# A change to a kernel

A Trainium2 kernel in raw Bass. Each change is traced through the code before it is run; then its result is given, and at the end why.

## The inputs

From the reference program:

~~~python
D_MODEL = 1024
BATCH = 1
SEQ = 512
DEPTH = 2
N_A_LAYERS = DEPTH // 2
N_B_LAYERS = DEPTH - N_A_LAYERS
D_FF = ((8 * D_MODEL // 3 + 255) // 256) * 256
N_FFN_PER_LAYER = 2
POOL_WINDOWS = (2, 4, 8, 16)
POOL_GROUPS = len(POOL_WINDOWS)
POOL_GROUP_DIM = D_MODEL // POOL_GROUPS
ATTN_GROUPS = ((128, 1), (512, 4), (2048, 16))
N_ATTN_GROUPS = len(ATTN_GROUPS)
HEAD_DIM = 64
HEADS_PER_GROUP = D_MODEL // (2 * HEAD_DIM)
QKV_WIDTH = N_ATTN_GROUPS * HEADS_PER_GROUP * HEAD_DIM
O_WIDTH = HEADS_PER_GROUP * HEAD_DIM
ROPE_THETA = 10000.0
N_NORMS_PER_LAYER = 6
RMS_EPS = 1e-6
NEG_BIG = -1e30
CTX_LEN = 256
GRID_W = 64
N_MIXERS = 4
GROUP_W = D_MODEL // N_MIXERS
D_MIX = GROUP_W * N_MIXERS
HG_DK = 64
HG_DV = 64
HG_HEADS = GROUP_W // HG_DV
HG_CHUNK = 64
GA_HEADS = GROUP_W // HEAD_DIM
GA_KV = GA_HEADS // 2
DF_V = 64
DF_QK = DF_V // 2
DF_HEADS = GROUP_W // DF_V
WN_HEADS = GROUP_W // HEAD_DIM
WN_KV = WN_HEADS // 2
WINDOW = 128
Q_BLOCK = 128
LN_EPS = 1e-5
def setup_inputs(seed=0):
    out = dict(first_inputs(seed))
    for name, value in second_inputs(seed + 1).items():
        if name != "x":
            out[name + "_2"] = value
    return out
def setup_inputs(seed=0):
    import zlib
    import numpy as np
    out = dict(_drawn_inputs(seed))
    spreads = {}
    factors = {'ctx_2': 8.0,
     'c_ctx_2': 4.564,
     'b_ada_2': 7.286,
     'hg_lb_logits_2': 8.0,
     'hg_norm_g_2': 8.0,
     'ga_q_norm_g_2': 8.0,
     'ga_k_norm_g_2': 8.0,
     'df_lambda_2': 8.0,
     'df_subln_g_2': 8.0,
     'wn_sink_2': 8.0}
    for name, (base, spread) in spreads.items():
        noise = np.random.default_rng([zlib.crc32(name.encode()), seed]).standard_normal(out[name].shape)
        drawn = base * np.exp(spread * noise) if base else spread * noise
        out[name] = __import__('jax').numpy.asarray(drawn.astype(out[name].dtype))
    for name, factor in factors.items():
        out[name] = (out[name] * factor).astype(out[name].dtype)
    return out
~~~

## The kernel

This version passes the check below. Parts that the changes do not touch are left out, as marked.

~~~python
import math
from contextlib import ExitStack, nullcontext
import numpy as np
import concourse.bass as bass
from concourse import mybir
from concourse.alu_op_type import AluOpType as ALU
F32 = mybir.dt.float32
F32R = mybir.dt.float32r
BF16 = mybir.dt.bfloat16
I32 = mybir.dt.int32
ACT = mybir.ActivationFunctionType
AX = mybir.AxisListType
P = 128
D = 1024
KC = D // P
SEQ, CTX = 512, 256
TOK = SEQ + CTX
# ... lines 18 to 22 left out
NEG = -1e30
HEAD = 64
# ... lines 25 to 36 left out
FOUR = 4 * P
# ... lines 38 to 44 left out
PAR_AT, _at = {}, 0
for _n, _w in PAR_WIDTHS.items():
    PAR_AT[_n] = _at
    _at += _w
NPAR = _at
# ... lines 50 to 57 left out
MASKS = ("ident", "g0diag", "g0prev", "g1diag", "g1off", "g2diag", "g2off", "wprev", "wnext", "blk32")
# ... lines 59 to 70 left out
        first = (d // 32) % 2 == 0
# ... lines 72 to 83 left out
        first = ((p // h) % 2 == 0)[:, None]
# ... lines 85 to 88 left out
    bias = lambda ok: np.where(ok, 0.0, NEG)
# ... lines 90 to 97 left out
    masks = np.concatenate([m[n] for n in MASKS], 1)
# ... lines 99 to 105 left out
ATTENDS = (("global", 0), ("global", 1), ("diff", 0), ("diff", 1), ("window", 0), ("window", 1))
FIRST_TILES = ("kq", "q", "qk", "qk", "qk", "q")
LATER_TILES = ("vg", "g", "vg", "vg", "vg", "g")
ATTEND_FILLS = [[(w, a) for w in LATER_TILES[a]] + [(w, a + 1) for w in "".join(FIRST_TILES[a + 1:a + 2])] for a in range(len(ATTENDS))]
ATTEND_TILES = [(w, 0) for w in FIRST_TILES[0]] + [t for f in ATTEND_FILLS for t in f]
Q_AT = (5, 6, 7, 6, 7, "e0")
K_AT = (4, 4, 5, "e0", "e1", "e1")
# ... lines 113 to 116 left out
        for part in FF_PARTS:
# ... lines 118 to 131 left out
        for hp in range(A_HEADS // 2):
# ... lines 133 to 140 left out
        for hp in range(2):
            for c in (0, 22, 4, 2, 6):
                w(c + hp)
        for what, a in ATTEND_TILES:
# ... lines 145 to 158 left out
    for layer in range(DEPTH):
# ... lines 160 to 166 left out
    at = lambda b: [LOADED[first + 4 * b + j] for j in range(4)]
    b = 0
    while b < blocks:
        e, step = b + 1, None
# ... lines 171 to 202 left out
def lay_out_parameters(a):
    fm = lambda v: v.reshape(-1, P).T
    both = lambda v: np.concatenate([v, v], 1).T
    every = lambda v: np.broadcast_to(v.reshape(1, -1), (P, v.size))
    cc = np.stack([a["c_2"][0], a["c_ctx_2"]]).reshape(2, KC, P).transpose(2, 1, 0).reshape(P, -1)
    parts = {
# ... lines 209 to 216 left out
    units = []
# ... lines 218 to 224 left out
def score_units(a, layer):
    kind, units = ATTENDS[a][0], []
    for i in range(NQ if layer < DEPTH - 1 else LQ):
        runs, masks = [(0, 0, SEQ), (SEQ, SEQ, CTX)], []
        if i >= LQ:
            runs = [(0, SEQ, CTX)]
        elif kind == "window":
            near = [j for j in range(i - 1, i + 2) if 0 <= j < LQ]
            runs = [(0, SEQ, CTX)]
            for b, j in enumerate(near):
                at = CTX + b * P
                if runs[-1][1] + runs[-1][2] == j * P and at % 512:
                    runs[-1] = (*runs[-1][:2], runs[-1][2] + P)
                else:
                    runs.append((at, j * P, P))
                if j != i:
                    masks.append((at, "wprev" if j < i else "wnext"))
        n = sum(r[2] for r in runs)
        if kind == "diff":
            for h in range(2):
                units.append(dict(i=i, lanes=[(HEAD * h + HEAD // 2 * m, HEAD // 2, h) for m in range(2)], runs=runs, masks=masks, n=n))
        else:
            units.append(dict(i=i, lanes=[(HEAD * h, HEAD, h) for h in range(2)], runs=runs, masks=masks, n=n))
    return units
def value_groups(a, layer):
    kind, groups = ATTENDS[a][0], []
    for j in (LQ, LQ + 1):
        groups.append(dict(j=j, q0=0, n=SEQ, masks=[]))
    for j in range(LQ):
        lo, hi = (max(j - 1, 0), min(j + 2, LQ)) if kind == "window" else (0, LQ)
        masks = [((i - lo) * P, "wnext" if i > j else "wprev") for i in range(lo, hi) if i != j and kind == "window"]
        groups.append(dict(j=j, q0=lo * P, n=(hi - lo) * P, masks=masks))
    if layer < DEPTH - 1:
# ... lines 258 to 275 stand in the diff
    def take(self, name, k=1):
        at = self.n.get(name, 0)
        self.n[name] = at + k
        return at
    def at(self, name):
        return self.n.get(name, 0)
# ... lines 282 to 286 left out
def build(nc, wts, par, con, tab, masks, levels, pos, x, ctx_in, out, scratch, stop=None):
    ctx = ExitStack()
    with ctx:
# ... lines 290 to 303 left out
        lrow = sb("lrow", [P, TOK], F32R)
        ones_r = sb("ones_r", [P, P], F32R)
# ... lines 306 to 309 left out
        pr = sb("pr", [P, NPAR])
# ... lines 311 to 314 left out
        ps = ctx.enter_context(nc.psum_tensor("ps", [P, 8, 512], F32))
        ada_all = ada[:, :, :, :].rearrange("p l m s -> p (l m) s")
        def col(name, i=0, n=1):
# ... lines 318 to 323 left out
        eps_c, ln_eps_c, one_c = sm[:, 0:1], sm[:, 1:2], sm[:, 2:3]
# ... lines 325 to 369 left out
        scores_full, negm_ready, scores_done = sem("scores_full"), sem("negm_ready"), sem("scores_done")
        parts_ready, t0_ready, sq2_ready, head_rstd = sem("parts_ready"), sem("t0_ready"), sem("sq2_ready"), sem("head_rstd")
        fv_ready, v_ready, aux_full, aux_done = sem("fv_ready"), sem("v_ready"), sem("aux_full"), sem("aux_done")
        gate_in, gate_ready = sem("gate_in"), sem("gate_ready")
        den_given, sink_ready, sink_added, lnd_ready = sem("den_given"), sem("sink_ready"), sem("sink_added"), sem("lnd_ready")
        lcol_ready, lt_full, lrow_ready = sem("lcol_ready"), sem("lt_full"), sem("lrow_ready")
        st_full, exp_done, v_used, o_free = sem("st_full"), sem("exp_done"), sem("v_used"), sem("o_free")
        osq_ready, orms_full, orms_ready = sem("osq_ready"), sem("orms_full"), sem("orms_ready")
        block = ctx.enter_context(nc.Block())
        def runs(n):
            return [(0, SEQ), (SEQ, CTX)] if n == TOK else [(0, n)]
        flat = ps[:, :, :].rearrange("p b n -> p (b n)")
        def banks(b, n):
            return flat[:, b * 512:b * 512 + n]
# ... lines 384 to 386 left out
        for layer in range(DEPTH):
            PHASES += [("ada", layer), ("scan", layer, 0), ("scan", layer, 1), ("attend", layer), ("mix", layer)]
        PHASES = PHASES[:stop]
        H_TOTAL = KC * (1 + sum(p[0] in ("ffn", "pool", "dilated", "mix") for p in PHASES))
        t0, ta, tbuf = area(0, TOK), area(TOK, SEQ), area(TOK + SEQ, SEQ)
        sq2 = area(TOK, TOK)
        fv2, v2, nlv, sg2, lcol = (area(TOK + 1024 + i * TOK, TOK) for i in range(5))
        pring = [area(6 * TOK + 1024 + i * SEQ, SEQ) for i in range(8)]
# ... lines 395 to 401 stand in the diff
        levels_of = [area(SX + i * LEVELS * P, LEVELS * P) for i in range(2)]
        SX += 2 * LEVELS * P
        qi = [area(SX + i * P, P) for i in range(3)]
        kd = [area(SX + (3 + i) * P, P) for i in range(2)]
# ... lines 406 to 420 left out
        def parts_of(at):
            if at == "e0":
                return ex[:, 0, :], ex[:, 1, :]
            if at == "e1":
                return ex[:, 2, :], ex[:, 3, :]
            return ahk(at, TOK), alk(at, TOK)
        def scale_of(kind):
            return (HEAD // 2 if kind == "diff" else HEAD) ** -0.5
        def out_tiles(layer):
            return NQ if layer < DEPTH - 1 else LQ
# ... lines 431 to 456 left out
        def groups(unit):
# ... lines 458 to 469 left out
        def far_products(way):
            out_ = []
            for l, s0, q0, n in ((6, 0, 64, 64), (5, 0, 32, 32), (5, 64, 96, 32)):
                if way:
                    s0, q0 = q0, s0
# ... lines 475 to 480 left out
        def x_parts(layer=None):
# ... lines 482 to 516 left out
        def _(pool):
            c = Tally()
            def remainder(n):
                pool.wait_ge(hi_done, n + 1)
                pool.tensor_tensor(wl[:, n % SPLIT, :], raw[:, LOADED[n] % RAW, :], wh[:, n % SPLIT, :].bitcast(F32),
                                   ALU.subtract).then_inc(lo_done, 1)
            def remainders(upto):
                n0 = c.at("tile")
                blocks = (upto - n0) // 4
                for b, times, _ in even_runs(n0, blocks):
                    with turns(pool, times) as i:
                        for j in range(4):
                            n = n0 + 4 * b + j
                            pool.wait_ge(hi_done, i * 4 + (n + 1))
                            pool.tensor_tensor(wl[:, n % SPLIT, :], raw[:, LOADED[n] % RAW, :], wh[:, n % SPLIT, :].bitcast(F32),
                                               ALU.subtract).then_inc(lo_done, 1)
# ... lines 533 to 552 left out
            def low_parts(parts, ready):
                for src, hi, lo in parts:
                    pool.wait_ge(part_hi, c.take("part") + 1)
                    pool.tensor_tensor(lo, src, hi.bitcast(F32), ALU.subtract).then_inc(ready, 1)
# ... lines 557 to 569 left out
        def _(act):
            c = Tally()
            def own(ins):
                c.take("own")
                ins.then_inc(act_own, 1)
                act.wait_ge(act_own, c.at("own"))
# ... lines 576 to 665 left out
            def attend_dilated(scale):
# ... lines 667 to 672 left out
                def evacuate(i):
                    for b, blocks in enumerate(groups(units[i])):
                        c.take("group")
                        if b % 2 == 0:
                            act.wait_ge(pt_full, c.at("group"))
                            if i >= 2:
                                act.wait_ge(o_full, u0 + i - 1)
                            n = len(blocks) * P
                            act.activation(pt[i % 2][:, blocks[0] * P:blocks[0] * P + n],
                                           ps[:, (c.at("group") - 1) % 2, 0:n], ACT.Copy).then_inc(pt_act, 1)
                for i, u in enumerate(units):
                    n = len(u["blocks"]) * P
                    act.wait_ge(neg_ready, u0 + i + 1)
                    if i >= len(p):
                        act.wait_ge(pt_full, ends[i - len(p)])
                    act.activation(p[i % len(p)][:, 0:n], slot(i, u), ACT.Exp, bias=neg1[:, i % 2:i % 2 + 1],
                                   scale=scale, accum_out=den[:, i % 3:i % 3 + 1]).then_inc(p_ready, 1)
# ... lines 690 to 724 left out
            def decays(s, t, way, layer):
# ... lines 726 to 730 left out
                last = t * P + (P - 1 if way == 0 else 0)
# ... lines 732 to 777 left out
            def head_square(a, what, n_tok):
                act.wait_ge(t0_ready, c.take("t0") + 1)
                act.activation(sq2[:, 0:n_tok], t0[:, 0:n_tok], ACT.Square).then_inc(sq2_ready, 1)
            def head_rstd_of(n, n_tok):
# ... lines 782 to 784 left out
                act.activation(b, b, ACT.Exp, scale=-0.5).then_inc(head_rstd, 1)
# ... lines 786 to 789 left out
            def fill_end(a, layer, what, n):
                if what == "v":
                    c.take("aux")
                elif ATTENDS[a][0] == "global" and what in "kq":
# ... lines 794 to 804 stand in the diff
                        gate_silu(n_tok)
                    elif ATTENDS[a][0] == "global" and what in "kq":
# ... lines 807 to 859 stand in the diff
                for k in range(KC):
                    get(d2a, "d2a")
                    if k >= 2:
                        get(p2a, "p2a")
                    n_tok = out_tiles(layer) * P
                    give(act.activation(lnsq(k)[:, 0:n_tok], hc[:, k, 0:n_tok], ACT.Square), a2p, "a2p")
                get(p2a, "p2a", 2)
                b = banks(6, n_tok)
                own(act.activation(b, b, ACT.Ln, bias=ln_eps_c, scale=1.0 / D))
# ... lines 869 to 883 left out
        def _(pe):
# ... lines 885 to 940 left out
            def turn_ada():
                pe.wait_ge(ada_taken, c.at("ada group") + 1)
# ... lines 943 to 1027 left out
                def scores(i):
                    u = units[i]
                    if i >= 2:
                        pe.wait_ge(p_ready, u0 + i - 1)
                    if i >= 1 and over(u) and over(units[i - 1]):
                        pe.wait_ge(p_ready, u0 + i)
                    for b, n in key_runs(i, u):
                        g, j, _ = u["blocks"][b]
                        masked = [a for a in range(b, b + n) if u["blocks"][a][2] is not None]
                        out_ = slot(i, u)[:, b * P:(b + n) * P]
                        ins = pe.matmul(out_, q(u, g), k(u, g, j, n), start=True, stop=not masked, skip_group_check=True)
                        for a in masked:
                            ins = pe.matmul(slot(i, u)[:, a * P:(a + 1) * P], mask("ident"), mask(u["blocks"][a][2]),
                                            start=False, stop=a == masked[-1], skip_group_check=True)
                    ins.then_inc(s_full, 1)
# ... lines 1043 to 1056 left out
                def values(i, last_group):
                    u = units[i]
                    for s, count in evacuated[last_group - len(groups(u)):last_group]:
                        pe.wait_ge(pt_act if s == "pt_act" else pt_dve, count)
                    if i >= 1:
                        pe.wait_ge(o_taken, u0 + i)
                    n = len(u["blocks"])
                    for b, (g, j, m) in enumerate(u["blocks"]):
                        ins = pe.matmul(o_psum, pt[i % 2][:, b * P:(b + 1) * P], v(u, g, j), start=b == 0, stop=b == n - 1)
                    ins.then_inc(o_full, 1)
# ... lines 1067 to 1159 left out
            def step(s, t, full):
                pe.wait_ge(kdt_ready, s + 1)
                pe.wait_ge(state_ready, s + c.at("way"))
                if full:
# ... lines 1164 to 1167 left out
                    for h in range(2):
                        vv = sv[:, t * P + h * HEAD:t * P + (h + 1) * HEAD]
# ... lines 1170 to 1195 left out
            def half_tile(n, n_tok, part):
                cols = runs(n_tok)
# ... lines 1198 to 1201 left out
            def fill_end(a, layer, what, n):
                if what == "v":
                    pe.wait_ge(fv_ready, c.take("fv") + 1)
                    for i in range(NQ):
                        ins = pe.transpose(flat[:, (2 * (n % 2)) * 512 + i * P:(2 * (n % 2)) * 512 + (i + 1) * P], fv2[:, i * P:(i + 1) * P], ident)
                    c.take("aux")
                    ins.then_inc(aux_full, 1)
                elif ATTENDS[a][0] == "global" and what in "kq":
                    pe.wait_ge(sq2_ready, c.take("sq2") + 1)
                    for b, (at, w) in enumerate(runs(tokens(what, layer))):
                        ins = pe.matmul(ps[:, 2 * (n % 2) + b, 0:w], const("blk"), sq2[:, at:at + w], start=True, stop=True)
                    c.take("aux")
                    ins.then_inc(aux_full, 1)
            def add_mask(lanes, name, last):
                for out_ in lanes:
                    ins = pe.matmul(out_, mask("ident"), mask(name), start=False, stop=last, skip_group_check=True)
# ... lines 1218 to 1322 stand in the diff
                n_tok = out_tiles(layer) * P
                y_hi = lambda k, run: ah[:, k * TOK + run[0]:k * TOK + run[0] + run[1]]
                y_lo = lambda k, run: al[:, k * TOK + run[0]:k * TOK + run[0] + run[1]]
                for m in range(KC):
                    wide(y_hi, y_lo, n_tok)
                for k in range(KC):
                    get(d2p, "d2p")
                    for b, (at, w) in enumerate(runs(n_tok)):
# ... lines 1331 to 1343 left out
        def _(dve):
            c = Tally()
            def own(ins):
                c.take("own")
                ins.then_inc(dve_own, 1)
                dve.wait_ge(dve_own, c.at("own"))
# ... lines 1350 to 1392 left out
            def down_loop(first, with_ada=False):
                n0 = c.take("tile", KC)
                with dve.Fori(0, KC // 4) as i:
# ... lines 1396 to 1404 left out
                    if with_ada:
# ... lines 1406 to 1408 left out
                        dve.tensor_copy(rows, ps[0:2, 6, :]).then_inc(ada_taken, 1)
# ... lines 1410 to 1412 left out
            def ffn_phase(layer, i):
                x_from_h(norm_gain(layer, 4 * i))
                for number, part in enumerate(FF_PARTS):
                    n0 = c.take("tile", 2 * part)
                    s0, o0, a0 = c.take("sil", part), c.take("own", part), c.take("a", part)
                    with dve.Fori(0, part // 2) as it:
                        for j in range(2):
# ... lines 1420 to 1427 left out
                            dve.tensor_tensor(lo, tt[:, j, :], hi.bitcast(F32), ALU.subtract).then_inc(a_ready, 1)
# ... lines 1429 to 1720 left out
            def fill_take(a, layer, what):
                kind, n_tok = ATTENDS[a][0], tokens(what, layer)
                n = tile()
                src = banks(2 * (n % 2), n_tok)
                if what == "v":
                    took(dve.tensor_copy(fv2[:, 0:n_tok], src), n)
                    dve.sem_inc(fv_ready, 1)
                elif what == "g":
                    took(dve.tensor_copy(sg2[:, 0:n_tok], src), n)
                    dve.sem_inc(gate_in, 1)
                elif kind == "global":
                    took(dve.tensor_copy(t0[:, 0:n_tok], src), n)
                    dve.sem_inc(t0_ready, 1)
                else:
                    hi, lo = parts_of((Q_AT if what == "q" else K_AT)[a])
                    z = 2 * SEQ if kind == "diff" else 0
                    if n_tok > SEQ:
                        own(dve.tensor_copy(hi[:, SEQ:n_tok], src[:, SEQ:n_tok]))
                        dve.tensor_tensor(lo[:, SEQ:n_tok], src[:, SEQ:n_tok], hi[:, SEQ:n_tok].bitcast(F32), ALU.subtract)
                    dve.stream_shuffle(tbuf, src[:, 0:SEQ], [i ^ (8 if kind == "diff" else 16) for i in range(32)])
                    took(dve.tensor_tensor(ta, src[:, 0:SEQ], tb[:, z:z + SEQ], ALU.mult), n)
                return n
            def fill_end(a, layer, what, n):
                kind, n_tok = ATTENDS[a][0], tokens(what, layer)
                if what == "g":
                    return
                if what == "v":
# ... lines 1748 to 1752 left out
                    dve.sem_inc(v_ready, 1)
# ... lines 1754 to 1756 left out
                if kind == "global":
# ... lines 1758 to 1762 left out
                    if n_tok > SEQ:
                        own(dve.tensor_copy(hi[:, SEQ:n_tok], t0[:, SEQ:n_tok]))
                        dve.tensor_tensor(lo[:, SEQ:n_tok], t0[:, SEQ:n_tok], hi[:, SEQ:n_tok].bitcast(F32), ALU.subtract)
# ... lines 1766 to 1768 left out
                own(dve.tensor_tensor(ta, ta, tbuf, ALU.add))
                own(dve.tensor_copy(hi[:, 0:SEQ], ta))
                c.take("parts")
                dve.tensor_tensor(lo[:, 0:SEQ], ta, hi[:, 0:SEQ].bitcast(F32), ALU.subtract).then_inc(parts_ready, 1)
# ... lines 1773 to 1820 stand in the diff
                    own(dve.tensor_copy(hcol[:, 0:cols], nr))
                    lanes_ = 4 if kind == "diff" else 2
                    to = lcol[:, 0:out_tiles(layer) * P].rearrange("p (i a w) -> p i a w", a=lanes_, w=P // lanes_)
# ... lines 1824 to 1834 stand in the diff
                        dve.wait_ge(orms_ready, c.take("orms") + 1)
                        own(dve.scalar_tensor_tensor(t, t, col("dfg", layer), banks(2, n_q), ALU.mult, ALU.mult))
                    own(dve.tensor_tensor(t, banks(0, n_q), t, ALU.mult))
# ... lines 1838 to 1843 stand in the diff
                    t = area((4 + m % 2) * TOK, TOK)
                    take_wide(t, n)
                    for s, (at, w) in enumerate(((0, SEQ), (SEQ, n - SEQ))):
                        if w:
# ... lines 1848 to 1851 left out
                for k in range(KC):
                    hv = hc[:, k, :][:, 0:n]
                    c.take("d2a")
                    dve.scalar_tensor_tensor(hv, banks(4, n), -1.0 / D, hv, ALU.mult, ALU.add).then_inc(d2a, 1)
# ... lines 1856 to 1880 left out
def lay_out(inputs):
    a = {k: np.asarray(v) for k, v in inputs.items()}
    con, masks, levels = constants()
# ... lines 1884 to 1894 left out
def program(nc, arrays, stop=None):
    args = []
    for name in _PROGRAM_INPUTS:
        v = arrays[name]
        args.append(nc.dram_tensor(name + "_dram", v.shape, mybir.dt.from_np(v.dtype), kind="ExternalInput").ap())
# ... lines 1900 to 1910 left out
~~~

## The check

Each version is built for the chip and then run in the instruction-level simulator with its race detector on. The run must end, and the outputs must be finite and agree with the reference within bounds. A version can fail by a data race, a semaphore race, a deadlock, NaN or inf, wrong values, a read of memory that it has not written, or a refusal by the build. The simulator fills memory that was never written with NaN and refuses most reads of bytes that still belong to an earlier tile. The race detector takes semaphore waits and drains, with what follows from them, as order. Queue order serves between TensorE's matmuls and transposes, except in the row-tile case below; on another engine it does not order a compute instruction's write after an earlier compute instruction's read, whatever the distance. It also counts as data races, when nothing orders them, two engines on one PSUM bank and 32-partition quadrant, reads included; two matmuls from different row tiles of one tiling mode into one bank and quadrant; and two Pool instructions in which different Q7 cores both read or both write the same 16 partitions, the cores being counted from each operand's start partition. A wait on an engine's compute instruction covers its earlier compute instructions. Most reads of SBUF or PSUM bytes last written under another tensor's name are refused, padding included.

## Change 1, to the kernel above

~~~diff
--- before.py
+++ after.py
@@ -258,18 +258,42 @@
         for j in (LQ, LQ + 1):
             groups.append(dict(j=j, q0=SEQ, n=CTX, masks=[]))
     w = HEAD // 2 if kind == "diff" else HEAD
-    for g in groups:
-        g["lanes"] = [(HEAD * h + at, w, h, m) for h in range(2) for m, at in enumerate(range(0, HEAD, w))]
-    return groups
-def attend_order(units, fills):
+    out = [dict(g, m=m, lanes=[(HEAD * h + at, w, h) for h in range(2)]) for g in groups for m, at in enumerate(range(0, HEAD, w))]
+    for i, g in enumerate(out):
+        mine = [k for k, o in enumerate(out) if (o["q0"] == SEQ) == (g["q0"] == SEQ)]
+        g["first"], g["last"] = i == mine[0], i == mine[-1]
+    return out
+def between(scores, fills):
     halves = [("half", t, part) for t in fills for part in range(2)]
     spread, out, done = max(len(halves) - 2, 0), [], 0
-    for u in range(len(units)):
-        out.append(("scores", u))
-        while done < -(-(u + 1) * spread // len(units)):
+    for u, one in enumerate(scores):
+        while done < -(-(u + 1) * spread // len(scores)):
             out.append(halves[done])
             done += 1
+        out += [one, ("exps", *one[1:])]
     return out + halves[done:]
+def attend_steps(layer):
+    steps = [("half", (w, 0), part) for w in FIRST_TILES[0] for part in range(2)]
+    scores = [("scores", 0, u) for u in range(len(score_units(0, layer)))]
+    steps += [("flush",), scores[0], ("exps", 0, 0)] + between(scores[1:], ATTEND_FILLS[0]) + [("rows", 0)]
+    for a in range(len(ATTENDS)):
+        last = a == len(ATTENDS) - 1
+        scores = [] if last else [("scores", a + 1, u) for u in range(len(score_units(a + 1, layer)))]
+        n, late = len(value_groups(a, layer)), []
+        steps.append(("begin", a))
+        for i in range(n):
+            steps += [("group", a, i)] + late
+            late = []
+            if scores and i % 2 and i < n - 1:
+                steps.append(scores.pop(0))
+                late = [("exps", *steps[-1][1:])]
+        if scores:
+            steps.append(scores.pop(0))
+            late = [("exps", *steps[-1][1:])]
+        steps += [("end", a)] + late
+        if not last:
+            steps += between(scores, ATTEND_FILLS[a + 1]) + [("rows", a + 1)]
+    return steps
 class Tally:
     def __init__(self):
         self.n = {}
@@ -395,7 +419,11 @@
         osq = area(6 * TOK + 1024, TOK)
         fv1 = area(4608, SEQ)
         negm, den2, lnd, nrow, esink = (st[:, i, :] for i in range(5))
-        ST_BANKS = (4, 5, 6, 7, 2, 3)
+        LAST = len(ATTENDS) - 1
+        def weight_bank(a, i, lane):
+            return ((2, 4, 6)[i % 3] if a == LAST else 2) + lane
+        def rounds(a):
+            return 3 if a == LAST else 1
         sq_q, sz, sk, sv, sg, so, sz2 = (area(i * TOK, TOK) for i in range(7))
         se, sw = area(7 * TOK, TOK), area(8 * TOK, TOK)
         SX = 7 * TOK
@@ -794,11 +822,14 @@
                     head_rstd_of(n, tokens(what, layer))
             def attend_phase(layer):
                 pending = []
-                def half(what, a, part):
-                    if pending:
+                def fill_ends():
+                    while pending:
                         fill_end(*pending.pop())
+                def half(fill, part):
+                    fill_ends()
                     if part == 0:
                         return
+                    what, a = fill
                     n = tile()
                     n_tok = tokens(what, layer)
                     if what == "g":
@@ -807,53 +838,60 @@
                         head_square(a, what, n_tok)
                     if what != "g":
                         pending.append((a, layer, what, n))
-                for what, a in ATTEND_TILES[0:len(FIRST_TILES[0])]:
-                    half(what, a, 0)
-                    half(what, a, 1)
-                while pending:
-                    fill_end(*pending.pop())
-                for a, (kind, hp) in enumerate(ATTENDS):
-                    units, scale = score_units(a, layer), scale_of(kind)
-                    u0 = c.at("scores")
-                    for step, *at in attend_order(units, ATTEND_FILLS[a]):
-                        if step == "half":
-                            half(*at[0], at[1])
-                            continue
-                        u = units[at[0]]
-                        act.wait_ge(negm_ready, c.take("scores") + 1)
-                        for lane in range(2):
-                            z, b = 2 * at[0] + lane, banks(4 + 2 * lane, u["n"])
-                            ins = act.activation(b, b, ACT.Exp, bias=negm[:, z:z + 1], scale=scale, accum_out=den2[:, z:z + 1])
-                        ins.then_inc(scores_done, 1)
-                        if pending:
-                            fill_end(*pending.pop())
-                    cols = 2 * len(units)
-                    act.wait_ge(scores_done, u0 + len(units))
-                    if kind == "window":
+                def exps(a, i):
+                    u, scale = score_units(a, layer)[i], scale_of(ATTENDS[a][0])
+                    act.wait_ge(negm_ready, c.take("scores") + 1)
+                    for lane in range(2):
+                        z, b = 2 * i + lane, banks(4 + 2 * lane, u["n"])
+                        ins = act.activation(b, b, ACT.Exp, bias=negm[:, z:z + 1], scale=scale, accum_out=den2[:, z:z + 1])
+                    ins.then_inc(scores_done, 1)
+                    fill_ends()
+                def rows(a):
+                    cols = 2 * len(score_units(a, layer))
+                    act.wait_ge(scores_done, c.at("scores"))
+                    if ATTENDS[a][0] == "window":
                         own(act.activation(esink[:, 0:cols], esink[:, 0:cols], ACT.Exp))
                         act.sem_inc(sink_ready, 1)
                         act.wait_ge(sink_added, c.take("sink") + 1)
                     act.activation(lnd[:, 0:cols], den2[:, 0:cols], ACT.Ln).then_inc(lnd_ready, 1)
-                    if pending:
-                        fill_end(*pending.pop())
+                    fill_ends()
                     n_q = out_tiles(layer) * P
                     act.wait_ge(lt_full, c.take("lt") + 1)
                     act.activation(lrow[:, 0:n_q], banks(4, n_q), ACT.Copy).then_inc(lrow_ready, 1)
-                    for g in value_groups(a, layer):
-                        for lane in g["lanes"]:
-                            t = c.take("item")
-                            act.wait_ge(st_full, t + 1)
-                            if t >= len(pring):
-                                act.wait_ge(v_used, t - len(pring) + 1)
-                            act.activation(pring[t % len(pring)][:, 0:g["n"]], ps[:, ST_BANKS[t % len(ST_BANKS)], 0:g["n"]],
-                                           ACT.Exp, scale=scale).then_inc(exp_done, 1)
-                    if kind == "diff":
-                        act.wait_ge(v_used, c.at("item"))
-                        act.activation(osq[:, 0:n_q], banks(0, n_q), ACT.Square).then_inc(osq_ready, 1)
-                        act.wait_ge(orms_full, c.take("orms") + 1)
-                        b = banks(2, n_q)
-                        own(act.activation(b, b, ACT.Ln, bias=eps_c, scale=1.0 / HEAD))
-                        act.activation(b, b, ACT.Exp, scale=-0.5).then_inc(orms_ready, 1)
+                def items(a, i):
+                    g, scale = value_groups(a, layer)[i], scale_of(ATTENDS[a][0])
+                    for lane in range(2):
+                        t = c.take("item")
+                        act.wait_ge(st_full, t + 1)
+                        if t >= len(pring):
+                            act.wait_ge(v_used, t - len(pring) + 1)
+                        act.activation(pring[t % len(pring)][:, 0:g["n"]], ps[:, weight_bank(a, i, lane), 0:g["n"]],
+                                       ACT.Exp, scale=scale).then_inc(exp_done, 1)
+                def end(a):
+                    if ATTENDS[a][0] != "diff":
+                        return
+                    n_q = out_tiles(layer) * P
+                    act.wait_ge(v_used, c.at("item"))
+                    act.activation(osq[:, 0:n_q], banks(0, n_q), ACT.Square).then_inc(osq_ready, 1)
+                    act.wait_ge(orms_full, c.take("orms") + 1)
+                    b = banks(2, n_q)
+                    own(act.activation(b, b, ACT.Ln, bias=eps_c, scale=1.0 / HEAD))
+                    act.activation(b, b, ACT.Exp, scale=-0.5).then_inc(orms_ready, 1)
+                for step, *at in attend_steps(layer):
+                    if step == "half":
+                        half(*at)
+                    elif step == "flush":
+                        fill_ends()
+                    elif step == "exps":
+                        exps(*at)
+                    elif step == "rows":
+                        rows(*at)
+                    elif step == "begin":
+                        items(at[0], 0)
+                    elif step == "group" and at[1] + 1 < len(value_groups(at[0], layer)):
+                        items(at[0], at[1] + 1)
+                    elif step == "end":
+                        end(*at)
             def mix(layer):
                 for m in range(KC):
                     tile()
@@ -1218,105 +1256,108 @@
                 return ins
             def attend_phase(layer):
                 pending = []
-                def half(what, a, part):
+                def fill_ends():
+                    while pending:
+                        fill_end(*pending.pop())
+                def half(fill, part):
+                    what, a = fill
                     n = c.at("tile")
                     if part == 0:
                         pe.wait_ge(lo_done, n + 1)
                         pe.wait_ge(taken, n + 3)
                         pe.wait_ge(aux_done, c.at("aux"))
+                        pe.wait_ge(exp_done, c.at("item"))
+                        pe.wait_ge(o_free, c.at("ended"))
                     half_tile(n, tokens(what, layer), part)
-                    if pending:
-                        fill_end(*pending.pop())
+                    fill_ends()
                     if part:
                         c.take("tile")
                         pending.append((a, layer, what, n))
-                for what, a in ATTEND_TILES[0:len(FIRST_TILES[0])]:
-                    half(what, a, 0)
-                    half(what, a, 1)
-                while pending:
-                    fill_end(*pending.pop())
-                for a, (kind, hp) in enumerate(ATTENDS):
+                def scores(a, i):
                     (qh, ql), (kh, kl) = parts_of(Q_AT[a]), parts_of(K_AT[a])
-                    units = score_units(a, layer)
-                    c.take("parts", len(FIRST_TILES[a]))
-                    pe.wait_ge(parts_ready, c.at("parts"))
-                    pe.wait_ge(exp_done, c.at("item"))
-                    filled = False
-                    for step, *at in attend_order(units, ATTEND_FILLS[a]):
-                        if step == "half":
-                            if not filled and a:
-                                pe.wait_ge(o_free, c.at("phase"))
-                            filled = True
-                            half(*at[0], at[1])
-                            continue
-                        u = units[at[0]]
-                        pe.wait_ge(scores_done, c.take("scores"))
-                        outs = [lambda col, n, lane=lane: flat[:, (4 + 2 * lane) * 512 + col:(4 + 2 * lane) * 512 + col + n] for lane in range(2)]
-                        for col_, tok, n in u["runs"]:
-                            for number, (x_, y_) in enumerate(((qh, kh), (qh, kl), (ql, kh))):
-                                for lane, (r0, w, h) in enumerate(u["lanes"]):
-                                    ins = pe.matmul(outs[lane](col_, n), x_[r0:r0 + w, u["i"] * P:(u["i"] + 1) * P], y_[r0:r0 + w, tok:tok + n],
-                                                    start=number == 0 and col_ % 512 == 0, stop=number == 2 and not u["masks"], skip_group_check=True)
-                        for number, (col_, name) in enumerate(u["masks"]):
-                            ins = add_mask([outs[lane](col_, P) for lane in range(2)], name, number == len(u["masks"]) - 1)
-                        ins.then_inc(scores_full, 1)
-                        if pending:
-                            fill_end(*pending.pop())
-                    if pending:
-                        fill_end(*pending.pop())
-                    c.take("phase")
-                    pe.wait_ge(lcol_ready, c.at("phase"))
+                    u = score_units(a, layer)[i]
+                    if i == 0:
+                        c.take("parts", len(FIRST_TILES[a]))
+                        pe.wait_ge(parts_ready, c.at("parts"))
+                        pe.wait_ge(lrow_ready, c.at("rows"))
+                        if a == 0:
+                            pe.wait_ge(exp_done, c.at("item"))
+                    pe.wait_ge(scores_done, c.take("scores"))
+                    outs = [lambda col, n, lane=lane: flat[:, (4 + 2 * lane) * 512 + col:(4 + 2 * lane) * 512 + col + n] for lane in range(2)]
+                    for col_, tok, n in u["runs"]:
+                        for number, (x_, y_) in enumerate(((qh, kh), (qh, kl), (ql, kh))):
+                            for lane, (r0, w, h) in enumerate(u["lanes"]):
+                                ins = pe.matmul(outs[lane](col_, n), x_[r0:r0 + w, u["i"] * P:(u["i"] + 1) * P], y_[r0:r0 + w, tok:tok + n],
+                                                start=number == 0 and col_ % 512 == 0, stop=number == 2 and not u["masks"], skip_group_check=True)
+                    for number, (col_, name) in enumerate(u["masks"]):
+                        ins = add_mask([outs[lane](col_, P) for lane in range(2)], name, number == len(u["masks"]) - 1)
+                    ins.then_inc(scores_full, 1)
+                    fill_ends()
+                def rows(a):
+                    fill_ends()
+                    pe.wait_ge(lcol_ready, c.take("rows") + 1)
                     for i in range(out_tiles(layer)):
                         ins = pe.transpose(flat[:, 4 * 512 + i * P:4 * 512 + (i + 1) * P], lcol[:, i * P:(i + 1) * P], ident)
                     ins.then_inc(lt_full, 1)
-                    pe.wait_ge(lrow_ready, c.at("phase"))
+                def begin(a):
+                    pe.wait_ge(lrow_ready, c.at("rows"))
                     settle()
                     pe.wait_ge(aux_done, c.at("aux"))
-                    pe.wait_ge(v_ready, sum(w == "v" for w, of in ATTEND_TILES if of <= a) + layer * sum(w == "v" for w, of in ATTEND_TILES))
-                    groups_ = value_groups(a, layer)
-                    lanes_ = len(groups_[0]["lanes"])
-                    t0_ = c.take("item", lanes_ * len(groups_))
-                    def weights(i):
-                        g = groups_[i]
-                        t = [t0_ + i * lanes_ + lane for lane in range(lanes_)]
-                        outs = [ps[:, ST_BANKS[x_ % len(ST_BANKS)], 0:g["n"]] for x_ in t]
-                        q = slice(g["q0"], g["q0"] + g["n"])
-                        key = slice(g["j"] * P, (g["j"] + 1) * P)
-                        for number, (x_, y_) in enumerate(((kh, qh), (kl, qh), (kh, ql), (None, None))):
-                            for lane, (r0, w, h, m) in enumerate(g["lanes"]):
-                                if number == 0 and t[lane] >= len(ST_BANKS):
-                                    pe.wait_ge(exp_done, t[lane] - len(ST_BANKS) + 1)
-                                r = slice(r0, r0 + w)
-                                stat, mov = (ones_r[r, :], lrow[r, q]) if x_ is None else (x_[r, key], y_[r, q])
-                                ins = pe.matmul(outs[lane], stat, mov, start=number == 0, stop=number == 3 and not g["masks"], skip_group_check=True)
-                                if number == 3 and not g["masks"]:
-                                    ins.then_inc(st_full, 1)
-                        for number, (at_, name) in enumerate(g["masks"]):
-                            ins = add_mask([o_[:, at_:at_ + P] for o_ in outs], name, number == len(g["masks"]) - 1)
-                        if g["masks"]:
-                            ins.then_inc(st_full, lanes_)
-                    def values(i):
-                        g = groups_[i]
-                        first = i == 0 or g["q0"] != groups_[i - 1]["q0"] and g["q0"] == SEQ
-                        last = i == len(groups_) - 1 or groups_[i + 1]["q0"] == SEQ and g["q0"] != SEQ
-                        for lane, (r0, w, h, m) in enumerate(g["lanes"]):
-                            t = t0_ + i * lanes_ + lane
-                            pe.wait_ge(exp_done, t + 1)
-                            vv = (nlv if m else v2)[:, g["j"] * P + HEAD * h:g["j"] * P + HEAD * (h + 1)]
-                            pe.matmul(flat[HEAD * h:HEAD * (h + 1), g["q0"]:g["q0"] + g["n"]], vv, pring[t % len(pring)][:, 0:g["n"]],
-                                      start=first and m == 0, stop=last, skip_group_check=True).then_inc(v_used, 1)
-                    ahead = 2 if lanes_ == 2 else 1
-                    for i in range(min(ahead, len(groups_))):
-                        weights(i)
-                    for i in range(len(groups_)):
-                        if i + ahead < len(groups_):
-                            weights(i + ahead)
-                        values(i)
-                    if kind == "diff":
+                    c.take("v", sum(w == "v" for w, of in ATTEND_TILES if of == a))
+                    pe.wait_ge(v_ready, c.at("v"))
+                    weights(a, 0)
+                def weights(a, i):
+                    (qh, ql), (kh, kl) = parts_of(Q_AT[a]), parts_of(K_AT[a])
+                    g = value_groups(a, layer)[i]
+                    c.take("item", 2)
+                    if i >= rounds(a):
+                        pe.wait_ge(exp_done, c.at("item") - 2 * rounds(a))
+                    outs = [ps[:, weight_bank(a, i, lane), 0:g["n"]] for lane in range(2)]
+                    q = slice(g["q0"], g["q0"] + g["n"])
+                    key = slice(g["j"] * P, (g["j"] + 1) * P)
+                    for number, (x_, y_) in enumerate(((kh, qh), (kl, qh), (kh, ql), (None, None))):
+                        for lane, (r0, w, h) in enumerate(g["lanes"]):
+                            r = slice(r0, r0 + w)
+                            stat, mov = (ones_r[r, :], lrow[r, q]) if x_ is None else (x_[r, key], y_[r, q])
+                            ins = pe.matmul(outs[lane], stat, mov, start=number == 0, stop=number == 3 and not g["masks"], skip_group_check=True)
+                            if number == 3 and not g["masks"]:
+                                ins.then_inc(st_full, 1)
+                    for number, (at_, name) in enumerate(g["masks"]):
+                        ins = add_mask([o_[:, at_:at_ + P] for o_ in outs], name, number == len(g["masks"]) - 1)
+                    if g["masks"]:
+                        ins.then_inc(st_full, 2)
+                def values(a, i):
+                    g = value_groups(a, layer)[i]
+                    for lane, (r0, w, h) in enumerate(g["lanes"]):
+                        t = c.take("value")
+                        pe.wait_ge(exp_done, t + 1)
+                        vv = (nlv if g["m"] else v2)[:, g["j"] * P + HEAD * h:g["j"] * P + HEAD * (h + 1)]
+                        pe.matmul(flat[HEAD * h:HEAD * (h + 1), g["q0"]:g["q0"] + g["n"]], vv, pring[t % len(pring)][:, 0:g["n"]],
+                                  start=g["first"], stop=g["last"], skip_group_check=True).then_inc(v_used, 1)
+                def end(a):
+                    c.take("ended")
+                    if ATTENDS[a][0] == "diff":
                         pe.wait_ge(osq_ready, c.take("osq") + 1)
                         for b, (at_, w) in enumerate(runs(out_tiles(layer) * P)):
                             ins = pe.matmul(ps[:, 2 + b, 0:w], const("blk"), osq[:, at_:at_ + w], start=True, stop=True)
                         ins.then_inc(orms_full, 1)
+                for step, *at in attend_steps(layer):
+                    if step == "half":
+                        half(*at)
+                    elif step == "flush":
+                        fill_ends()
+                    elif step == "scores":
+                        scores(*at)
+                    elif step == "rows":
+                        rows(*at)
+                    elif step == "begin":
+                        begin(*at)
+                    elif step == "group":
+                        if at[1] + 1 < len(value_groups(at[0], layer)):
+                            weights(at[0], at[1] + 1)
+                        values(*at)
+                    elif step == "end":
+                        end(*at)
             def mix(layer):
                 wait_a(KC)
                 settle()
@@ -1773,48 +1814,40 @@
                 dve.wait_ge(parts_ready, c.at("parts"))
             def attend_phase(layer):
                 pending = []
-                def half(what, a, part):
-                    if pending:
+                def fill_ends():
+                    while pending:
                         fill_end(*pending.pop())
+                def half(fill, part):
+                    fill_ends()
                     if part:
-                        n = fill_take(a, layer, what)
-                        pending.append((a, layer, what, n))
-                for what, a in ATTEND_TILES[0:len(FIRST_TILES[0])]:
-                    half(what, a, 0)
-                    half(what, a, 1)
-                while pending:
-                    fill_end(*pending.pop())
-                for a, (kind, hp) in enumerate(ATTENDS):
-                    units, scale = score_units(a, layer), scale_of(kind)
-                    u0 = c.at("scores")
-                    for step, *at in attend_order(units, ATTEND_FILLS[a]):
-                        if step == "half":
-                            half(*at[0], at[1])
-                            continue
-                        u, z = units[at[0]], 2 * at[0]
-                        dve.wait_ge(scores_full, c.take("scores") + 1)
-                        both = flat[:, 4 * 512:8 * 512].rearrange("p (a n) -> p a n", a=2)[:, :, 0:u["n"]]
-                        m2 = negm[:, z:z + 2]
-                        own(dve.tensor_reduce(m2, both, AX.X, ALU.max))
-                        if kind == "window":
-                            sinks = pr[:, PAR_AT["sink"] + layer * 4 + hp:PAR_AT["sink"] + layer * 4 + hp + 3:2]
-                            own(dve.scalar_tensor_tensor(m2, m2, scale, sinks, ALU.mult, ALU.max))
-                            own(dve.tensor_tensor(esink[:, z:z + 2], sinks, m2, ALU.subtract))
-                            ins = dve.tensor_scalar(m2, m2, -1.0, None, ALU.mult)
-                        else:
-                            ins = dve.tensor_scalar(m2, m2, -scale, None, ALU.mult)
-                        ins.then_inc(negm_ready, 1)
-                        if pending:
-                            fill_end(*pending.pop())
-                    cols = 2 * len(units)
+                        what, a = fill
+                        pending.append((a, layer, what, fill_take(a, layer, what)))
+                def scores(a, i):
+                    kind, hp = ATTENDS[a]
+                    u, scale, z = score_units(a, layer)[i], scale_of(kind), 2 * i
+                    dve.wait_ge(scores_full, c.take("scores") + 1)
+                    both = flat[:, 4 * 512:8 * 512].rearrange("p (a n) -> p a n", a=2)[:, :, 0:u["n"]]
+                    m2 = negm[:, z:z + 2]
+                    own(dve.tensor_reduce(m2, both, AX.X, ALU.max))
+                    if kind == "window":
+                        sinks = pr[:, PAR_AT["sink"] + layer * 4 + hp:PAR_AT["sink"] + layer * 4 + hp + 3:2]
+                        own(dve.scalar_tensor_tensor(m2, m2, scale, sinks, ALU.mult, ALU.max))
+                        own(dve.tensor_tensor(esink[:, z:z + 2], sinks, m2, ALU.subtract))
+                        ins = dve.tensor_scalar(m2, m2, -1.0, None, ALU.mult)
+                    else:
+                        ins = dve.tensor_scalar(m2, m2, -scale, None, ALU.mult)
+                    ins.then_inc(negm_ready, 1)
+                    fill_ends()
+                def rows(a):
+                    kind, scale = ATTENDS[a][0], scale_of(ATTENDS[a][0])
+                    cols = 2 * len(score_units(a, layer))
                     if kind == "window":
                         dve.wait_ge(sink_ready, c.take("sink") + 1)
                         own(dve.tensor_tensor(den2[:, 0:cols], den2[:, 0:cols], esink[:, 0:cols], ALU.add))
                         dve.sem_inc(sink_added, 1)
                     if a in (0, 4):
                         own(dve.memset(lcol, 0.0))
-                    c.take("phase")
-                    dve.wait_ge(lnd_ready, c.at("phase"))
+                    dve.wait_ge(lnd_ready, c.take("rows") + 1)
                     nr = nrow[:, 0:cols]
                     own(dve.tensor_tensor(nr, negm[:, 0:cols], lnd[:, 0:cols], ALU.subtract))
                     own(dve.tensor_scalar(nr, nr, 1.0 / scale, None, ALU.mult))
@@ -1824,11 +1857,12 @@
                     of = lambda v: v.rearrange("p (i a) -> p i a", a=lanes_)
                     dve.tensor_copy(to[:, :, :, 0], of(hcol[:, 0:cols].bitcast(F32)))
                     dve.tensor_tensor(to[:, :, :, 1], of(nr), of(hcol[:, 0:cols].bitcast(F32)), ALU.subtract).then_inc(lcol_ready, 1)
-                    if pending:
-                        fill_end(*pending.pop())
+                    fill_ends()
+                def end(a):
+                    kind, hp = ATTENDS[a]
                     n_q = out_tiles(layer) * P
                     dve.wait_ge(gate_ready, c.take("gate") + 1)
-                    c.take("item", sum(len(g["lanes"]) for g in value_groups(a, layer)))
+                    c.take("item", 2 * len(value_groups(a, layer)))
                     dve.wait_ge(v_used, c.at("item"))
                     t = sg2[:, 0:n_q]
                     if kind == "diff":
@@ -1838,6 +1872,17 @@
                     dve.sem_inc(o_free, 1)
                     y = 2 * ["scan", "global", "diff", "window"].index(kind) + hp
                     split(t, ahk(y, TOK)[:, 0:n_q], alk(y, TOK)[:, 0:n_q], a_ready, "a")
+                for step, *at in attend_steps(layer):
+                    if step == "half":
+                        half(*at)
+                    elif step == "flush":
+                        fill_ends()
+                    elif step == "scores":
+                        scores(*at)
+                    elif step == "rows":
+                        rows(*at)
+                    elif step == "end":
+                        end(*at)
             def mix(layer):
                 n = out_tiles(layer) * P
                 for m in range(KC):
~~~

### Trace

1. Hunks in order.
- `value_groups`: each group now carries one `m`, two lanes, and `first`/`last`; diff groups double in number.
- `between`/`attend_steps`: one step list for all engines; scores of attend a+1 run inside the groups of a.
- `ST_BANKS` becomes `weight_bank`: banks 2,3, or 2..7 for the last attend; `rounds` is 1 or 3.
- ACT: `exps`, `rows`, `items`, `end` (banks 4-7, `den2`, `lnd`, `lrow`, `pring`, `osq`).
- PE: `half` gains waits on `exp_done` and `o_free`; `scores`, `rows`, `begin`, `weights`, `values`, `end`.
- DVE: `scores` (`negm`, `esink`), `rows` (`lcol`), `end` (`sg2`, `o_free`), dispatch.

2. Step list by hand, layer 0. Attend 0 has 6 score units and 2+4+2 = 8 groups. After `begin(0)`, scores of attend 1 follow groups 1, 3, 5 (7 is excluded by `i < n - 1`), and a fourth follows the loop; its exps come after `end(0)`. Two remain. `between` with FILLS[1] = g1,q2,k2 has 6 halves and spread 4: g halves, scores 4, q halves, scores 5, k halves, `rows(1)`. A diff attend has 16 groups and 12 units. From attend 3 to 4, scores go after groups 1..11, so all 6 are consumed and `between([], ...)` returns only halves. Tile order still follows `ATTEND_TILES`.

3. Does the late `exps` deadlock PE against ACT? After group 1, PE issues scores(1,0), then group 2: weights(3), values(2). weights(3) waits `exp_done` at 8-2 = 6, which is items 0..2. ACT did items(2) in step group 1, does items(3) in group 2, and only then exps(1,0), whose `negm_ready` comes from DVE after `scores_full`. The next PE scores waits `scores_done`, behind items already fed. At the end of a diff attend, ACT's `end` waits `v_used` before the late exps; PE issues those values and `orms_full` without needing the late exps. No cycle.

4. Score banks 4-7. scores(a+1,0) could overwrite the transposed row sums in banks 4 and 5; `pe.wait_ge(lrow_ready, c.at("rows"))` closes that, with rows at a+1 by then. Each later unit waits `scores_done`. The transposes follow `lcol_ready`, which follows `lnd_ready`, which follows every exp.

5. Weight banks. Normal: group i≥1 waits for group i-1's exps, one round. Last attend: group 3 takes item to 8 and waits 8-6 = 2, so group 0's exps on banks 2,3 are done; group 4 waits 4 for banks 4,5. Banks 4-7 are free there because `scores` is empty when `last`. Different row tiles never meet in one bank: lanes 0 and 1 use separate banks, and reuse goes through ACT.

6. Fill tiles alternate between banks 0,1 and 2,3, shared with values and weights. `half` part 0 waits `exp_done` for all items and `o_free` for all ended attends; DVE's `o_free` follows `own(...)` reads of `banks(0, n_q)` and, for diff, `banks(2, n_q)`. Every attend has at least a g fill before `begin`, so the next weights and values inherit these waits.

7. Accumulation. For a diff attend `mine[0]` is the m=0 part of j=LQ, covering q 0..511 of bank 0; q0=512 groups have their own first in bank 1. The Trainium skill's PSUM page says `first_mm` clears the bank over the written quadrants, and lanes h write partitions 0-63 and 64-127, so neither lane clears the other. The m=1 matmuls start False and add, as required.

8. Statistics written early. `negm` of a+1 is written while a's groups run: rows(a) read it through `own`. `den2` is rewritten by ACT after `negm_ready`; DVE reached that past its `lnd_ready` wait, hence past the Ln read. `esink` for attends 4 and 5 is consumed in `rows` under `own`. `lcol` of a+1 follows end(a), whose `v_used` wait covers the older transposes. `lrow` is rewritten after `lt_full`, which PE raises after all weights of a.

9. `pring` and `osq`: item t≥8 waits `v_used` t-7, and ACT runs at most one group ahead. `osq` overlays ring slots 0,1 and is written after every `v_used`; ACT waits `orms_full` before new items.

10. Q/K places. Scores of a+1 during groups of a use (6,4), (7,5), (6,e0), (7,e1), (e0,e1). Writes of a+2's parts still come after end(a). Outputs y are 2,3,4,5,6,7; end(2) writes 4 while attend 3 uses 6 and e0; end(3) writes 5 while attend 4 uses 7 and e1; end(4) writes 6 while attend 5 uses e0 and e1. None is live.

11. Is FIRST_TILES of a+1 finished in time? DVE's `rows(a)` ends with `fill_ends()`, before scores(a+1,0); PE waits `parts_ready`. In `rows`, PE's `fill_ends` precedes its lcol wait, and ACT's follows `lnd_ready`, which PE does not need first. The chain proceeds.

12. DVE neighbours: `split(t, ...)` in end(0) reads `sg2`; the next DVE write is the g1 fill, `tensor_copy(sg2[:, 0:n_tok], src)`. Formerly scores(1,0) with its `own` waits stood between. Now no printed wait between them covers the split's last read: PE's wait is on `o_free`, raised before split. Does split itself wait? Its body, `tile` and `took` are left out. The call passes `a_ready` with the tally name "a", and the printed `fill_end` ends similar work with `dve.wait_ge(parts_ready, c.at("parts"))`. No printed line proves a race.

13. Counts: `v` accumulates the same totals as the removed sum; "value" in PE matches "item" in ACT. The printed code no longer uses `attend_order` or `ST_BANKS`.

14. Weighing: no certain fault was found. The riskiest access by printed lines is scores(a+1) into banks 4-7 beside a's groups, closed by the `lrow_ready` and `scores_done` waits. The residual doubt is the unseen tail of `split` against the g1 fill, which would be a data race. The forecast is a pass.

Verdict before the run: it passes the check (chance of passing: 68 in 100).

### Result

The version passed the check. It also gave the right result on a Trainium2 chip.

## Why change 1 passed

A near version deadlocked:

~~~text
DeadlockException: Deadlock detected!
simulate(): machine quiescent with 19 timeline(s) still parked — deadlock:
  core 0 I-14500: parked on SemWait { wait: SyncWait { sync_type: semaphore, id: 155, ant_name: Some("parts_ready"), wait_mode: sem_ge_imm, wait_value: Some(2), wait_reg: None }, receive_overhead_ns: 12 }
  core 0 I-1738: parked on SemWait { wait: SyncWait { sync_type: semaphore, id: 106, ant_name: Some("hi_done"), wait_mode: sem_ge_reg, wait_value: None, wait_reg: Some("Pool_tmp_1735") }, receive_overhead_ns: 35 }
[cut]
~~~

From that version to this one:

~~~diff
--- before.py
+++ after.py
@@ -276,5 +276,5 @@
     steps = [("half", (w, 0), part) for w in FIRST_TILES[0] for part in range(2)]
     scores = [("scores", 0, u) for u in range(len(score_units(0, layer)))]
-    steps += [scores[0], ("exps", 0, 0)] + between(scores[1:], ATTEND_FILLS[0]) + [("rows", 0)]
+    steps += [("flush",), scores[0], ("exps", 0, 0)] + between(scores[1:], ATTEND_FILLS[0]) + [("rows", 0)]
     for a in range(len(ATTENDS)):
         last = a == len(ATTENDS) - 1
@@ -881,4 +881,6 @@
                     if step == "half":
                         half(*at)
+                    elif step == "flush":
+                        fill_ends()
                     elif step == "exps":
                         exps(*at)
@@ -1343,4 +1345,6 @@
                     if step == "half":
                         half(*at)
+                    elif step == "flush":
+                        fill_ends()
                     elif step == "scores":
                         scores(*at)
@@ -1872,4 +1876,6 @@
                     if step == "half":
                         half(*at)
+                    elif step == "flush":
+                        fill_ends()
                     elif step == "scores":
                         scores(*at)
~~~

The tightest place is the opening of `attend_steps`. FIRST_TILES[0] is "kq", and a half ends the fill left pending by an earlier one, so after the last half q is still in `pending`. PE's `scores(0, 0)` takes `len(FIRST_TILES[a])` = 2 and runs `pe.wait_ge(parts_ready, c.at("parts"))`; its own `fill_ends()` stands at the end of that function.

By the code, q's `parts_ready` increment is DVE's, in `fill_end`. It needs PE's `const("blk")` matmul over `sq2` and ACT's root factors. Without a flush each engine defers that work: PE behind `parts_ready`, DVE behind `scores_full`, ACT behind `negm_ready`. The count stays at 1, which is the message's wait for 2 on "parts_ready". The Pool wait on "hi_done" is likely a follow-on.

The added `("flush",)` step, dispatched to `fill_ends()` on ACT, PE and DVE, ends q before `scores[0]`. The removed code did the same with a `while pending` loop. Later attends need no flush step: PE's `rows(a)` calls `fill_ends()` before its `lcol_ready` wait, and ACT and DVE end theirs inside `rows(a)`, ahead of `scores(a + 1, 0)`.

Beside that, scores in banks 4-7 run during the value groups under the `lrow_ready` and `scores_done` waits.

The trace in hindsight. Steps 3 and 4 carried the pass, with step 11 for the later attends: the interleaved waits form no cycle and banks 4-7 are guarded. The most fragile line was passed over: no step mentions `("flush",)`, and step 11 asks only about FIRST_TILES of a+1, not attend 0, where one q fill is still pending. Step 12 rested on the left-out body of `split`; the pass settles, for the simulator's detector, that no race on `sg2` was reported, and the separate chip run gave the right result.

To carry over. When a per-engine loop is rebuilt as one step list with deferred `pending` work, check at the first consumer that each engine finishes its deferred part before any wait that depends on it, the first trip included.
